# A change to a kernel

A Trainium2 kernel in raw Bass. Each change is traced through the code before it is run; then its result is given, and at the end why.

## The inputs

From the reference program:

~~~python
D_MODEL = 2048
BATCH = 1
SEQ = 256
DEPTH = 2
BRANCH_W = D_MODEL // 2
N_BRANCH = 4
CHUNK = 64
EPS = 1e-6
GDN_HEADS = 8
GDN_DK = BRANCH_W // GDN_HEADS
GDN_CONV = 4
GDN_QKV = 3 * BRANCH_W
HGRN_HEADS = 8
HGRN_DK = BRANCH_W // HGRN_HEADS
S5_GROUP = 16
S5_GROUPS = BRANCH_W // S5_GROUP
S5_STATE = 64
RET_HEADS = 8
RET_DK = BRANCH_W // RET_HEADS
ROPE_BASE = 10000.0
MAX_START = 4096
GATE_COLS = N_BRANCH * D_MODEL
SPLIT_SIZES = (GDN_QKV, GDN_HEADS, GDN_HEADS, BRANCH_W,
               BRANCH_W, BRANCH_W, BRANCH_W, BRANCH_W,
               BRANCH_W, BRANCH_W,
               BRANCH_W, BRANCH_W, BRANCH_W, BRANCH_W,
               GATE_COLS)
N_IN = sum(SPLIT_SIZES)
kernel_name = 'hybrid_gdn_hgrn2_s5_retention_gated_merge'
~~~

The reference program's inputs, by name, type and shape:

~~~text
x: float32 [1, 256, 2048]
positions: int32 [1, 256]
norm_w: float32 [2, 2048]
w_in: float32 [2, 2048, 22544]
gdn_conv_w: float32 [2, 3072, 4]
gdn_a_log: float32 [2, 8]
gdn_dt_bias: float32 [2, 8]
gdn_norm_w: float32 [2, 128]
hgrn_lb_logits: float32 [2, 1024]
hgrn_norm_w: float32 [2, 128]
s5_lambda_re: float32 [2, 64, 64]
s5_lambda_im: float32 [2, 64, 64]
s5_log_dt: float32 [2, 64]
s5_b_re: float32 [2, 64, 64, 16]
s5_b_im: float32 [2, 64, 64, 16]
s5_c_re: float32 [2, 64, 16, 64]
s5_c_im: float32 [2, 64, 16, 64]
s5_d: float32 [2, 1024]
s5_glu_w: float32 [2, 1024, 1024]
s5_glu_b: float32 [2, 1024]
w_branch: float32 [2, 4, 1024, 2048]
w_out: float32 [2, 2048, 2048]
final_norm_w: float32 [2048]
~~~

## The kernel

This version passes the check below. Parts that the changes do not touch are left out, as marked.

~~~python
import math
from contextlib import ExitStack
import numpy as np
import concourse.bass as bass
from concourse import mybir
P = 128
D_MODEL, SEQ, DEPTH = 2048, 256, 2
BRANCH_W = D_MODEL // 2
UNITS = BRANCH_W // P
KT = D_MODEL // P
KB = BRANCH_W // P
EPS = 1e-6
# ... lines 13 to 64 left out
GA_N, GB_N, HA_N, RA_N, SA_N = 20, 4, 11, 5, 4
# ... lines 66 to 103 left out
def trunk_kernel(nc, A, out):
# ... lines 105 to 108 left out
    with ctx:
# ... lines 110 to 113 left out
        def sem(name):
            return ctx.enter_context(nc.semaphore(name))
# ... lines 116 to 137 left out
        ident, upto, neg_upto, after, mask_dt, mask_ds = (sq[:, a, :] for a in range(6))
# ... lines 139 to 177 left out
        gk, gq, gv = (mix[:, n, :] for n in range(3))
        gate_s = mix[:, :, :].rearrange("p (a b) n -> p a (b n)", a=2)
        gcols = sb("gcols", [P, NCOL])
        g_later = in_work(2, P)
        g_bc = sq[:, 2, :]
        dec_t = in_work(3, P)
        dec_s = in_work(2, P)
        gnorm = sb("gnorm", [P, 4])
        gfac = sb("gfac", [P, 12])
        am = sb("am", [P, 2, P])
        kx = in_work(P)
        xm = [in_work(2, P) for n in range(2)]
# ... lines 190 to 205 left out
        g_o, r_o = xm
# ... lines 207 to 221 left out
        assert work_at[0] == 2 * UNITS * SEQ
        rope_at, rope_n, rms = (v.rearrange("p a n -> p (a n)") for v in (rr, vb, vn))
        def y_parts(c):
            hi = (y_parts_b[:, 0], y_parts_b[:, 1], y_parts_a[:, 2],
                  y_parts_c[:, 4096:6144].rearrange("p (u n) -> p u n", u=UNITS))[c]
            return hi, y_parts_a[:, N_BRANCH if c == 2 else c]
        def y_whole(c):
            return zs if c == 2 else yT[:, c]
        PJ = [bank("PJ0"), bank("PJ1")]
        GA, GB, HA, RA = (bank(n) for n in ("GA", "GB", "HA", "RA"))
        S2 = ctx.enter_context(nc.psum_tensor("S2", [P, 2, 512], f32))
        SA, SB = S2[:, 0, :], S2[:, 1, :]
        x_banks = (GA, HA, SA, SB, RA, PJ[1])
        gate_banks = ((SB, HA), (PJ[0], PJ[1]))
        branch_banks = ((GA, GB), (SA, RA))
        turn_banks = (SB, HA, GA, GB)
        out_banks = ((PJ[0], PJ[1]), (SA, RA))
        squares_in, consts_in, x_in, pos_in, x_out = (
            sem("squares_in"), sem("consts_in"), sem("x_in"), sem("pos_in"), sem("x_out"))
        s5_in, s5_act, s5_dve = sem("s5_in"), sem("s5_act"), sem("s5_dve")
        vec_in, ab_in, params_in, params_used = sem("vec_in"), sem("ab_in"), sem("params_in"), sem("params_used")
        raw_full = [sem(f"raw_full{s}") for s in range(RING)]
        raw_used = [sem(f"raw_used{s}") for s in range(RING)]
        hi_ready, split_used = sem("hi_ready"), sem("split_used")
        h_hi_ready = sem("h_hi_ready")
        y_hi_ready, y_lo_ready = sem("y_hi_ready"), sem("y_lo_ready")
        ret_in = sem("ret_in")
        bc_in, bc_used, bc_padded = sem("bc_in"), sem("bc_used"), sem("bc_padded")
        vec_rowsT, vec_ready = sem("vec_rowsT"), sem("vec_ready")
        s5_rows_ready, s5_rowsT, s5_par_ready = sem("s5_rows_ready"), sem("s5_rowsT"), sem("s5_par_ready")
        x_scaled, x_half, x_summed, x_weighed, final_ready, final_act, final_w_in = (
            sem("x_scaled"), sem("x_half"), sem("x_summed"), sem("x_weighed"), sem("final_ready"), sem("final_act"),
            sem("final_w_in"))
        diag_ready, sq_ready, ms_ready, rms_ready, h_ready = (
            sem("diag_ready"), sem("sq_ready"), sem("ms_ready"), sem("rms_ready"), sem("h_ready"))
        turned, turn_hi, turn_lo = sem("turned"), sem("turn_hi"), sem("turn_lo")
        ab_hi, ab_split, ab_staged, ab_projected = (
            sem("ab_hi"), sem("ab_split"), sem("ab_staged"), sem("ab_projected"))
        ab_written, ab_ready, act_p, dve_p = sem("ab_written"), sem("ab_ready"), sem("act_p"), sem("dve_p")
        g_ready, gc_written, cols_ready = sem("g_ready"), sem("gc_written"), sem("cols_ready")
        pj_read = sem("pj_read")
        ga_w, ga_r = sem("ga_written"), sem("ga_read")
        gb_w, gb_r = sem("gb_written"), sem("gb_read")
# ... lines 265 to 271 stand in the diff
        g_ms_ready, g_rs_ready = sem("g_ms_ready"), sem("g_rs_ready")
        h_ms_ready, h_rs_ready = sem("h_ms_ready"), sem("h_rs_ready")
        r_var_ready, r_rs_ready = sem("r_var_ready"), sem("r_rs_ready")
        hsig_staged, hsig_used = sem("hsig_staged"), sem("hsig_used")
        hq_staged, hv_staged, hgrn_used = sem("hq_staged"), sem("hv_staged"), sem("hgrn_used")
        rope_staged, roped, rv_staged, ret_used = (
            sem("rope_staged"), sem("roped"), sem("rv_staged"), sem("ret_used"))
        u_staged, s5_used = sem("u_staged"), sem("s5_used")
        phase_rounded, phase_ready, sincos_ready, x_re_im_ready = (
            sem("phase_rounded"), sem("phase_ready"), sem("sincos_ready"), sem("x_re_im_ready"))
        gz_staged, hz_staged, rz_staged = sem("gz_staged"), sem("hz_staged"), sem("rz_staged")
        units_done = sem("units_done")
        gelu_hi_done, gelu_split, glu_sig, glu_done = (
            sem("gelu_hi_done"), sem("gelu_split"), sem("glu_sig"), sem("glu_done"))
        gated, mixed = sem("gated"), sem("mixed")
        rope_ready, rope_done = sem("rope_ready"), sem("rope_done")
        W = A["w_in"].rearrange("l (k p) n -> l p k n", p=P)
        WB = A["w_branch"].rearrange("l c (k p) n -> l c p k n", p=P)
        WO = A["w_out"].rearrange("l (k p) n -> l p k n", p=P)
        WG = A["s5_glu_w"].rearrange("l (k p) n -> l p k n", p=P)
        XV = A["x"].rearrange("b (a p) n -> (b p) a n", p=P)
        OV = out.rearrange("b (a p) n -> (b p) a n", p=P)
        block = ctx.enter_context(nc.Block())
        @block.sync
        def _(sp):
            sp.dma_start(x_tok[:, 1, :], XV[:, 1, :]).then_inc(x_in, 16)
            sp.dma_start(sq[:, :, :], A["c_squares"]).then_inc(squares_in, 16)
            for l in range(DEPTH):
                r0 = l * RAW_USES
                def load(i, base, source):
                    sp.wait_ge(raw_used[i % RING], base + (i // RING + 1))
                    sp.dma_start(raw_w[i % RING][:, :, :], source.rearrange("l p k n -> (l p) k n")).then_inc(
                        raw_full[i % RING], 16)
                for u in range(UNITS):
                    base = r0 + u * USES
                    for i in range(HALVES):
                        if l == 0 and u == 0 and i == RING - 1:
                            for name, dst in (("c_masks", masks), ("c_cmask", cmask)):
                                sp.dma_start(dst[:, :, :], A[name]).then_inc(consts_in, 16)
                            for name, dst in (("c_cols", ccols), ("c_steps", steps), ("c_lsel", lsel)):
                                sp.dma_start(dst[:, :], A[name]).then_inc(consts_in, 16)
                            sp.dma_start(vn[:, :, :].rearrange("p a n -> p (a n)").bitcast(i32),
                                         A["positions"].to_broadcast([P, SEQ])).then_inc(pos_in, 16)
# ... lines 315 to 344 left out
        def _(pool):
            pool.sem_inc(pj_read, 2)
            pool.sem_inc(split_used, RING)
            for s in raw_used + [ga_r, gb_r, ha_r, ra_r, sa_r, gdn_qkv_used, hgrn_used, ret_used, s5_used,
# ... lines 349 to 365 left out
                for a, (b, m) in enumerate(((0, 0), (1, 1), (0, 1), (1, 0))):
                    nc.gpsimd.tensor_tensor(b_t[:, a], b_raw[:, b], scale[m], ALU.mult)
                cview = bc_pad[:, 2:4, :].rearrange("p n (g s) -> p n g s", g=2)
                for a in range(2):
                    nc.gpsimd.tensor_tensor(
                        cview[:, a], c_raw[:, a, :].unsqueeze(1).to_broadcast([P, 2, S5_STATE]),
                        cmask[:, a, :].rearrange("p (g s) -> p g s", g=2), ALU.mult)
                pool.drain()
                bview = bc_pad[:, 0:2, :].rearrange("p n (j g c) -> p n j g c", j=ST, g=2)
                for g in range(2):
                    rows_g = slice(64 * g, 64 * g + 64)
                    nc.gpsimd.tensor_tensor(bview[rows_g, 0, :, g, :], b_t[rows_g, 0], b_t[rows_g, 1],
                                            ALU.subtract)
                    nc.gpsimd.tensor_tensor(bview[rows_g, 1, :, g, :], b_t[rows_g, 2], b_t[rows_g, 3],
                                            ALU.add)
                pool.drain().then_inc(bc_padded, 1)
            for l in range(DEPTH):
                l1 = l + 1
                pool.wait_ge(params_used, l1)
                rows = [(V_NORM, A["norm_w"][ds(l, 1), :], 16), (V_LB0, A["hgrn_lb_logits"][0:1, :], 8),
                        (V_LB1, A["hgrn_lb_logits"][1:2, :], 8), (V_S5D, A["s5_d"][ds(l, 1), :], 8),
                        (V_GLUB, A["s5_glu_b"][ds(l, 1), :], 8), (V_GNW, A["gdn_norm_w"][ds(l, 1), :], 1),
                        (V_HNW, A["hgrn_norm_w"][ds(l, 1), :], 1)]
                for r, src, n in rows:
                    pool.dma_start(vec_rows[r:r + n, :], src.rearrange("l (t p) -> (l t) p", p=P)).then_inc(
                        vec_in, 16)
                if l == 0:
                    pool.wait_ge(ms_ready, 1)
                    nc.gpsimd.tensor_tensor(x_rs[:, :], x_rs[:, :], mhalf[:, 0:2], ALU.pow).then_inc(rms_ready, 1)
                pool.dma_start(w_ab[:, :].rearrange("p (k n) -> p k n", k=KT),
                               W[ds(l, 1), :, :, GAB:GAB + 2 * UNITS].rearrange(
                                   "l p k n -> (l p) k n")).then_inc(ab_in, 16)
                pool.dma_start(conv_w[:, :, :], A["gdn_conv_w"][ds(l, 1), :, :].rearrange(
                    "l (t p) k -> (l p) t k", p=P)).then_inc(params_in, 16)
                pool.dma_start(a_log[:, :], A["gdn_a_log"][ds(l, 1), :].to_broadcast([P, UNITS])).then_inc(
                    params_in, 16)
                pool.dma_start(dt_bias[:, :], A["gdn_dt_bias"][ds(l, 1), :].to_broadcast([P, UNITS])).then_inc(
                    params_in, 16)
                if l:
                    pool.wait_ge(ms_ready, l1)
                    nc.gpsimd.tensor_tensor(x_rs[:, :], x_rs[:, :], mhalf[:, 0:2], ALU.pow).then_inc(rms_ready, 1)
                else:
                    pool.wait_ge(consts_in, 16 * 5)
# ... lines 409 to 415 stand in the diff
                    nc.gpsimd.tensor_tensor(gnorm[:, :], gnorm[:, :], mhalf[:, 0:4], ALU.pow).then_inc(
                        gnorm_ready, 1)
                    pool.dma_start(ret_decay[:, :], A["c_ret"][:, ds(u, 1), :].rearrange(
                        "p a n -> p (a n)")).then_inc(ret_in, 16)
                    if n1 < DEPTH * UNITS:
                        s5_matrices(n1)
                    def inverse_root(ms):
                        nc.gpsimd.tensor_tensor(ms[:, 2:4], ms[:, 0:2], eps_p[:, :], ALU.add)
                        pool.drain()
                        nc.gpsimd.tensor_tensor(ms[:, 2:4], ms[:, 2:4], mhalf[:, 0:2], ALU.pow)
                        pool.drain()
                        return nc.gpsimd.tensor_scalar(ms[:, 2:4], ms[:, 2:4], math.sqrt(P), 1.0, ALU.mult, ALU.mult)
                    pool.wait_ge(h_ms_ready, n1)
                    inverse_root(h_ms).then_inc(h_rs_ready, 1)
                    pool.wait_ge(r_var_ready, n1)
                    nc.gpsimd.tensor_tensor(r_rs[:, :], r_rs[:, :], mhalf[:, 0:2], ALU.pow).then_inc(r_rs_ready, 1)
                    pool.wait_ge(g_ms_ready, n1)
                    inverse_root(g_ms)
                    pool.drain()
                    nc.gpsimd.tensor_tensor(g_ms[:, 2:4], g_ms[:, 2:4], gfac[:, 6:8], ALU.mult).then_inc(
                        g_rs_ready, 1)
            pool.wait_ge(ms_ready, DEPTH + 1)
            nc.gpsimd.tensor_tensor(x_rs[:, :], x_rs[:, :], mhalf[:, 0:2], ALU.pow).then_inc(rms_ready, 1)
        @block.scalar
        def _(act):
            A_ = nc.scalar.activation
            act.dma_start(x_tok[:, 0, :], XV[:, 0, :]).then_inc(x_in, 16)
            for n, name in enumerate(("s5_lambda_re", "s5_lambda_im")):
                act.dma_start(lam[:, n, :], A[name].rearrange("l (j g) p -> (l j) (g p)", g=2)).then_inc(s5_in, 16)
            act.dma_start(log_dt[:, :], A["s5_log_dt"].rearrange("l (j g) -> (l j) g", g=2)).then_inc(s5_in, 16)
            def square_x(c, a):
                return A_(gate_s[:, a, :], x_tok[:, a, c * WIDE:(c + 1) * WIDE], ACT.Square,
                          accum_out=x_sq[:, c, a:a + 1])
            act.wait_ge(x_in, 16 * 2)
            for c in range(CHUNKS):
                square_x(c, 0)
                act.drain()
            act.drain().then_inc(sq_ready, 2)
            act.wait_ge(s5_in, 16 * 3)
            A_(log_dt[:, :], log_dt[:, :], ACT.Exp).then_inc(s5_act, 1)
            def split_hi(i, s0, r0):
                act.wait_ge(split_used, s0 + (i + 1))
                act.wait_ge(raw_full[i % RING], r0 * 16 + 16 * (i // RING + 1))
                A_(w_hi[i % RING][:, :, :], raw_w[i % RING][:, :, :], ACT.Copy).then_inc(hi_ready, 1)
            for l in range(DEPTH):
                l1 = l + 1
                sl, rl = l * SPLITS, l * RAW_USES
                if l == 0:
                    split_hi(0, sl, rl)
                    act.wait_ge(s5_dve, 1)
                    A_(s5_rows[:, 0, :], lam_t[:, 0, :], ACT.Exp)
                    A_(lam_t[:, 2, :], lam_t[:, 0, :], ACT.Tanh, scale=0.5)
                for i in range(KT // 2):
# ... lines 469 to 471 left out
                    for j in range(2):
                        k = 2 * i + j
                        last = A_(h_hi[:, k, :], x_banks[i % XBANKS][:, j * SEQ:(j + 1) * SEQ], ACT.Copy,
# ... lines 475 to 477 left out
                A_(w_abp[:, 0:KT * 2 * UNITS], w_ab[:, :], ACT.Copy).then_inc(ab_hi, 1)
# ... lines 479 to 484 left out
                def phases(n):
                    for j in range(ST):
                        A_(s5_re[:, j, :], steps[:, :], ACT.Copy, scale=s5_par[:, 1, n * ST + j:n * ST + j + 1])
                    act.drain()
                    A_(s5_im, s5_re, ACT.Copy, bias=MAGIC).then_inc(phase_rounded, 1)
                def sines(n):
                    act.wait_ge(phase_ready, n + 1)
                    A_(s5_sin, s5_re, ACT.Sin, scale=-SIN_TURN)
                    A_(s5_cos, s5_re, ACT.Sin, scale=SIN_TURN / 2)
                    act.drain()
                def cosines():
                    A_(s5_cos, s5_cos, ACT.Square, scale=math.sqrt(2.0))
                    act.drain()
                    A_(s5_cos, s5_cos, ACT.Copy, scale=-1.0, bias=1.0).then_inc(sincos_ready, 1)
                def gate_logits():
                    act.wait_ge(ab_projected, l1)
                    A_(abT, RA[0:2 * UNITS, 0:SEQ], ACT.Copy).then_inc(ab_staged, 1)
                def gate_exps():
                    act.wait_ge(dve_p, l1)
                    A_(lb_t[:, 0:2, :], lb_t[:, 0:2, :], ACT.Exp)
                    A_(gate_t[:, 0], ab[:, :, 0:UNITS], ACT.Exp, scale=-1.0)
                    A_(gate_t[:, 2], gate_t[:, 2], ACT.Exp, scale=-1.0)
                    act.wait_ge(params_in, 16 * PAR_DMAS * l1)
                    A_(a_log[:, :], a_log[:, :], ACT.Exp)
                    act.drain()
                    A_(gate_t[:, 2], gate_t[:, 2], ACT.Ln, bias=1.0).then_inc(act_p, 1)
                def rope_sines():
                    act.wait_ge(rope_ready, 1)
                    A_(rope_sin[:, :], rms, ACT.Sin, scale=SIN_TURN)
                    A_(rope_cos[:, :], rms, ACT.Sin, scale=SIN_TURN / 2)
                    act.drain()
                    A_(rope_cos[:, :], rope_cos[:, :], ACT.Square, scale=math.sqrt(2.0))
                    act.drain().then_inc(rope_done, 1)
                for u in range(UNITS):
                    n = l * UNITS + u
                    n1 = n + 1
                    s0, r0 = sl + u * HALVES, rl + u * USES
                    ga0, gb0 = n * GA_N, n * GB_N
                    ha0, sa0, cv0 = n * HA_N, n * SA_N, n * 3
                    def projected(b):
                        act.wait_ge(split_used, s0 + (2 * b + 2 + RING))
                        return PJ[b % 2][:, 0:SEQ]
                    def ahead(i):
# ... lines 528 to 538 stand in the diff
                        A_((gk, gq, gv)[m], src, ACT.Copy, scale=tap(m, CONV - 1)).then_inc(pj_read, 1)
                    def tap(m, k):
                        part = (1, 0, 2)[m]
                        return conv_w[:, ds(u + part * UNITS, 1), k:k + 1].rearrange("p a b -> p (a b)")
                    def silu_conv(m, square=None):
                        act.wait_ge(conv_summed, cv0 + (m + 1))
                        t = (gk, gq, gv)[m]
                        last = A_(t, t, ACT.Silu)
                        if square is not None:
                            act.drain()
                            last = A_(square, t, ACT.Square)
                        last.then_inc(conv_done, 1)
                    def square_sums(src, ms, scale):
                        for a in range(2):
                            last = A_(junk[:, a, :], src[:, a * P:(a + 1) * P], ACT.Square,
                                      scale=scale[a], accum_out=ms[:, a:a + 1])
                        return last
                    def gate_of(branch):
                        return yT[:, branch, ds(u, 1), :].rearrange("p a n -> p (a n)")
                    def copy_r(s):
                        act.wait_ge(ga_w, ga0 + (4 + 2 * (s - 1)))
                        A_(rr[:, :, :], GA[:, 0:2 * P], ACT.Copy).then_inc(ga_r, 1)
                    def values_back(val, staged, stage):
                        act.wait_ge(ra_w, n * RA_N + stage)
                        A_(val[:, :, :], RA[:, 0:2 * P], ACT.Copy).then_inc(ra_r, 1)
                        act.drain().then_inc(staged, 1)
                    def stage_rope(m, b):
                        src = projected(b)
                        A_(rx[m][:, :], src, ACT.Copy)
                        A_(rsw[m][0:64, :], src[64:128, :], ACT.Copy)
                        A_(rsw[m][64:128, :], src[0:64, :], ACT.Copy).then_inc(pj_read, 1)
                        act.drain().then_inc(rope_staged, 1)
                    def stage_bc():
                        act.wait_ge(sa_w, sa0 + 1)
                        A_(bc_T[:, :, :], SA, ACT.Copy).then_inc(sa_r, 1)
                    def stage_u():
                        act.wait_ge(s5_used, n1)
                        A_(s_u[:, :], projected(B_SU), ACT.Copy).then_inc(pj_read, 1)
                        act.drain().then_inc(u_staged, 1)
                    ahead(0)
                    if u == 0:
                        stage_u()
# ... lines 581 to 597 left out
                        act.wait_ge(gcols_ready, n1)
# ... lines 599 to 605 left out
                    else:
# ... lines 607 to 609 left out
                        act.wait_ge(gcols_ready, n1)
# ... lines 611 to 645 left out
                    A_(hv[:, :, :], projected(B_HI), ACT.Copy).then_inc(pj_read, 1)
# ... lines 647 to 661 left out
                    A_(rv[:, :, :], projected(B_RV), ACT.Copy).then_inc(pj_read, 1)
# ... lines 663 to 675 left out
                    for a in range(2):
                        last = A_(h_o[:, a, :], HA[:, a * P:(a + 1) * P], ACT.Copy, scale=h_ms[:, 2 + a:3 + a])
# ... lines 678 to 685 left out
                    act.wait_ge(ga_w, ga0 + 19)
                    square_sums(GA, g_ms, (gfac[:, 6:7], gfac[:, 7:8]))
# ... lines 688 to 692 left out
                    for a in range(2):
                        last = A_(g_o[:, a, :], GA[:, a * P:(a + 1) * P], ACT.Copy, scale=g_ms[:, 2 + a:3 + a])
                    last.then_inc(ga_r, 1)
# ... lines 696 to 707 left out
                def y_high(m):
                    hi = y_parts(MERGE_ORDER[m])[0]
                    src = y_whole(MERGE_ORDER[m])
                    for k in range(0, UNITS, 4):
                        last = A_(hi[:, k:k + 4, :], src[:, k:k + 4, :], ACT.Copy)
# ... lines 713 to 720 left out
                def turn_high(i):
                    act.wait_ge(turned, l * (KT // 2) + i + 1)
                    A_(h_hi[:, 2 * i:2 * i + 2, :], turn_banks[i % 4].rearrange("p (k n) -> p k n", k=2),
                       ACT.Copy).then_inc(turn_hi, 1)
# ... lines 725 to 728 left out
                A_(gelu_hi, yT[:, 2], ACT.Copy).then_inc(gelu_hi_done, 1)
# ... lines 730 to 788 left out
            for c in range(2):
                for a in range(2):
                    xv = x_tok[:, a, c * WIDE:(c + 1) * WIDE]
                    last = A_(xv, xv, ACT.Copy, scale=x_rs[:, a:a + 1])
                last.then_inc(final_act, 1)
        @block.vector
        def _(dve):
            TS, TT, STT = nc.vector.tensor_scalar, nc.vector.tensor_tensor, nc.vector.scalar_tensor_tensor
# ... lines 797 to 806 left out
            def reduce_turns(dst, angle, n_buf):
# ... lines 808 to 811 left out
                for c in (C1, C2, C3):
                    STT(angle, n_buf, -c, angle, ALU.mult, ALU.add)
# ... lines 814 to 827 left out
            def square_x(c, a, squares):
                xv = x_tok[:, a, c * WIDE:(c + 1) * WIDE]
                return STT(squares, xv, 1.0, xv, ALU.mult, ALU.mult, accum_out=x_sq[:, c, a:a + 1])
# ... lines 831 to 838 left out
            def mean_square(n):
                dve.wait_ge(sq_ready, 2 * n)
                STT(x_rs[:, :], x_sq[:, CHUNKS - 1, :], 1.0 / D_MODEL, x_part[:, :], ALU.mult, ALU.add).then_inc(
# ... lines 842 to 855 left out
            def s5_growth():
# ... lines 857 to 871 left out
                STT(L(8), L(2), 2.0, L(8), ALU.mult, ALU.mult)
# ... lines 873 to 902 left out
            def s5_params():
                dve.wait_ge(s5_rowsT, 1)
                CP(s5_par[:, :, 0:STATE_ROWS], GB[:, P:P + 4 * STATE_ROWS].rearrange("p (a n) -> p a n", a=4))
                dve.drain().then_inc(s5_par_ready, 1)
            def diagonal(n):
                dve.wait_ge(rms_ready, n)
                for a in range(2):
                    TS(am[:, a, :], ident, x_rs[:, a:a + 1], None, ALU.mult)
# ... lines 911 to 915 left out
            for l in range(DEPTH):
# ... lines 917 to 921 left out
                CP(vec[:, :], GB[:, 0:V_ROWS]).then_inc(vec_ready, 1)
# ... lines 923 to 928 left out
                def s5_phases(n):
                    dve.wait_ge(phase_rounded, n + 1)
                    STT(s5_re, s5_im, MAGIC, s5_re, ALU.subtract, ALU.subtract).then_inc(phase_ready, 1)
                for i in range(KT // 2):
                    dve.wait_ge(h_hi_ready, l * (KT // 2) + i + 1)
                    for j in range(2):
                        k = 2 * i + j
                        last = STT(h_lo[:, k, :], x_banks[i % XBANKS][:, j * SEQ:(j + 1) * SEQ],
# ... lines 937 to 947 left out
                def gate_sums():
# ... lines 949 to 960 left out
                    STT(gate_t[:, 2], gate_t[:, 1], -1.0, gate_t[:, 1], ALU.mult, ALU.max)
                    dve.drain().then_inc(dve_p, 1)
                def gate_steps():
# ... lines 964 to 969 left out
                    STT(gate_g[:, :, :], gate_t[:, 3], -1.0, a_log[:, :].unsqueeze(1).to_broadcast([P, 2, UNITS]),
                        ALU.mult, ALU.mult).then_inc(g_ready, 1)
                def bounds():
# ... lines 973 to 981 left out
                    STT(lb_t[:, 1, :], lb_t[:, 1, :], lsel[:, ds(l, 1)], lb_t[:, 0, :], ALU.mult, ALU.add)
# ... lines 983 to 996 left out
                for u in range(UNITS):
                    n = l * UNITS + u
                    n1 = n + 1
                    ga0, gb0, ha0 = n * GA_N, n * GB_N, n * HA_N
# ... lines 1001 to 1004 left out
                    def conv_taps(m):
                        dve.wait_ge(conv_staged, cv0 + (m + 1))
                        t = (gk, gq, gv)[m]
                        for k in range(CONV - 2, -1, -1):
                            last = STT(t, conv_in[m][:, k:k + SEQ], tap(m, k), t, ALU.mult, ALU.add)
# ... lines 1010 to 1015 left out
                    def level_mask(s, dst):
                        TT(dst[:, :, :], am[:, :, :], lower[:, s, :].unsqueeze(1).to_broadcast([P, 2, P]), ALU.mult)
                    def invert(s):
                        if s + 1 < LEVELS:
                            level_mask(s + 1, xm[(s + 1) % 2])
                        dve.wait_ge(ga_w, ga0 + (5 + 2 * (s - 1)))
                        first = 0 if s + 1 < LEVELS else 2
                        TT(tt[:, first:4, :].rearrange("p a n -> p (a n)"),
                           tt[:, first:4, :].rearrange("p a n -> p (a n)"), GA[:, first * P:4 * P], ALU.subtract)
                        dve.drain().then_inc(ga_r, 1)
# ... lines 1026 to 1077 left out
                    def finish(branch, bank_, weight):
# ... lines 1079 to 1081 left out
                        return STT(dst, bank_[:, 0:SEQ], vec[:, weight:weight + 1], dst, ALU.mult, ALU.mult)
                    def unit_gates():
                        dve.wait_ge(gdn_qkv_used, n1)
                        CP(gcols[:, :], unit_cols[:, ds(u, 1), :].rearrange("p a c -> p (a c)"))
                        for a in range(2):
                            TS(g_later[:, a, :], after, gate_g[:, a, ds(u, 1)], None, ALU.mult)
                        CP(g_bc, gate_g[:, 1, ds(u, 1)].to_broadcast([P, P]))
                        dve.drain().then_inc(gcols_ready, 1)
# ... lines 1090 to 1106 left out
                        ahead(3)
                        gate_columns()
                        unit_gates()
                        ahead(4)
                        conv_taps(1)
                        if n == 0:
                            s5_phases(0)
                        ahead(5)
                        bounds()
                        ahead(6)
                    else:
                        unit_gates()
                        ahead(0)
                        ahead(1)
                        dve.wait_ge(sincos_ready, n1)
                        s5_turn(0)
                        ahead(2)
                        s5_add(0)
                        conv_taps(0)
                        ahead(3)
                        ahead(4)
                        s5_turn(1)
                        conv_taps(1)
                        ahead(5)
                        s5_add(1)
                        ahead(6)
                    dve.wait_ge(gb_w, gb0 + 3)
                    TS(gnorm[:, :], GB[:, 0:4], EPS, None, ALU.add).then_inc(gb_r, 1)
                    dve.drain().then_inc(gsum_ready, 1)
                    dve.wait_ge(hsig_staged, n1)
                    dve.wait_ge(hgrn_used, n1)
                    lb0, lb1, lb2 = (lb[:, u, c:c + 1] for c in range(3))
                    TS(hf[:, :], hsig[:, 0, :], lb0, lb1, ALU.mult, ALU.add)
                    TS(hk[:, :], hsig[:, 0, :], lb2, lb0, ALU.mult, ALU.add)
                    dve.drain().then_inc(hsig_used, 1)
                    dve.wait_ge(gnorm_ready, n1)
                    TT(gfac[:, 0:2], gnorm[:, 0:2], gcols[:, C_BETA0:C_BETA1 + 1], ALU.mult)
                    TS(gfac[:, 6:8], gnorm[:, 2:4], DK_SCALE, None, ALU.mult)
                    dve.drain()
                    TT(gfac[:, 2:4], gfac[:, 0:2], gnorm[:, 0:2], ALU.mult)
                    dve.drain()
                    TS(gfac[:, 4:6], gfac[:, 2:4], -1.0, None, ALU.mult)
# ... lines 1149 to 1157 stand in the diff
                    dve.wait_ge(ga_w, ga0 + 2)
                    dve.wait_ge(dec_masked, n1)
                    TT(g_att[:, :, :].rearrange("p a n -> p (a n)"), GA[:, 0:3 * P],
                       dec_t[:, :, :].rearrange("p a n -> p (a n)"), ALU.mult)
                    dve.drain().then_inc(ga_r, 1)
                    ahead(8)
                    TT(tt[:, 0:2, :], ident.unsqueeze(1).to_broadcast([P, 2, P]), xm[0][:, :, :], ALU.subtract)
                    level_mask(1, xm[1])
                    dve.wait_ge(ga_w, ga0 + 3)
                    STT(tt[:, 2:4, :], GA[:, 0:2 * P].rearrange("p (a n) -> p a n", a=2), -1.0,
                        ident.unsqueeze(1).to_broadcast([P, 2, P]), ALU.mult, ALU.add)
                    dve.drain().then_inc(ga_r, 1)
                    if u:
                        s5_scan(0)
                        ahead(9)
                        s5_scan(1)
                        ahead(10)
                        invert(1)
                        dve.wait_ge(hq_staged, n1)
                        h_scores(0)
                        ahead(11)
                        h_scores(1)
                        ahead(12)
                        invert(2)
                        h_scores(2)
                        ahead(13)
                        h_scores(3)
                        ahead(14)
                    else:
                        if n == 0:
                            dve.wait_ge(sincos_ready, n1)
                            s5_turn(0)
                            ahead(9)
                            s5_add(0)
                        else:
                            s5_turn(1)
                            ahead(9)
                            s5_add(1)
                        ahead(10)
                        invert(1)
                        dve.wait_ge(hq_staged, n1)
                        h_scores(0)
                        if n == 0:
# ... lines 1201 to 1239 left out
                    dve.wait_ge(gb_w, gb0 + 4)
                    for a in range(2):
                        last = TS(vb[:, a, :], GB[:, a * P:(a + 1) * P], gfac[:, a:a + 1], None, ALU.mult)
                    last.then_inc(gb_r, 1)
# ... lines 1244 to 1252 left out
                    dve.wait_ge(ga_w, ga0 + 16)
                    CP(vn[:, 0, :], GA[:, 0:P])
                    dve.drain().then_inc(ga_r, 1)
# ... lines 1256 to 1266 left out
                    dve.wait_ge(ga_w, ga0 + 17)
                    STT(vt[:, :], GA[:, 0:P], gfac[:, 5:6], vb[:, 1, :], ALU.mult, ALU.add)
                    dve.drain().then_inc(ga_r, 1)
# ... lines 1270 to 1276 left out
                    dve.wait_ge(ga_w, ga0 + 18)
                    CP(vn[:, 1, :], GA[:, 0:P])
                    dve.drain().then_inc(ga_r, 1)
# ... lines 1280 to 1286 left out
                    STT(yT[:, 2, ds(u, 1), :].rearrange("p a n -> p (a n)"), s_u[:, :],
# ... lines 1288 to 1290 left out
                    dve.wait_ge(ga_w, ga0 + 20)
                    dve.wait_ge(gz_staged, n1)
                    finish(0, GA, V_GNW).then_inc(ga_r, 1)
# ... lines 1294 to 1399 left out
            for a in range(2):
                last = STT(x_tok[:, a, n], x_tok[:, a, n], x_rs[:, a:a + 1], final_w[:, n], ALU.mult, ALU.mult)
            last.then_inc(final_ready, 1)
        @block.tensor
        def _(pe):
            def MM(o, w, m, start=True, stop=True):
                return nc.tensor.matmul(o, w, m, start=start, stop=stop)
            TR = nc.tensor.transpose
            pe.wait_ge(squares_in, 16)
            def three_pass(o, w, k, h, first, last):
                (wh, wl), (mh, ml) = w(k), h(k)
                MM(o, wh, mh, first, False)
                MM(o, wh, ml, False, False)
                return MM(o, wl, mh, False, last)
            for l in range(DEPTH):
# ... lines 1415 to 1417 left out
                MM(GB[:, 0:V_ROWS], vec_rows[:, :], ident[0:V_ROWS, 0:V_ROWS]).then_inc(vec_rowsT, 1)
                pe.wait_ge(diag_ready, l1)
                x0 = l * (KT // 2)
                def scale_x(i):
                    if i >= XBANKS:
                        pe.wait_ge(h_ready, x0 + (i - XBANKS + 1))
                    for j in range(2):
                        for a in range(2):
                            last = MM(x_banks[i % XBANKS][:, j * SEQ + a * P:j * SEQ + (a + 1) * P],
                                      x_tok[:, a, (2 * i + j) * P:(2 * i + j + 1) * P], am[:, a, :])
# ... lines 1428 to 1431 left out
                def s5_rows_turn():
                    pe.wait_ge(s5_rows_ready, 1)
                    for a in range(4):
                        last = MM(GB[:, P + a * STATE_ROWS:P + (a + 1) * STATE_ROWS], s5_rows[:, a, :],
                                  ident[0:STATE_ROWS, 0:STATE_ROWS])
# ... lines 1437 to 1442 left out
                            lambda k: (w_abp[:, k * AB:k * AB + P], w_abp[:, (KT + k) * AB:(KT + k) * AB + P]), k,
                            lambda k: (h_hi[:, k, :], h_lo[:, k, :]), k == 0, k == KT - 1)
                    last.then_inc(ab_projected, 1)
                def ab_turn():
                    pe.wait_ge(ab_staged, l1)
                    for a in range(2):
                        last = MM(RA[:, SEQ + a * AB:SEQ + (a + 1) * AB], abT[:, a * P:(a + 1) * P], ident[0:AB, 0:AB])
                    last.then_inc(ab_written, 1)
                def gate_sums():
                    pe.wait_ge(g_ready, l1)
                    MM(RA[:, 0:2 * UNITS], upto, gate_g[:, :, :].rearrange("p a u -> p (a u)"))
                    MM(RA[:, 2 * UNITS:3 * UNITS], after, gate_g[:, 0, :]).then_inc(gc_written, 1)
                for u in range(UNITS):
                    n = l * UNITS + u
                    n1 = n + 1
                    pj0, ga0, gb0, ha0 = n * NB, n * GA_N, n * GB_N, n * HA_N
                    ra0, sa0, cv0 = n * RA_N, n * SA_N, n * 3
                    r0 = rl + u * USES
                    def project(i):
                        b, h = i // 2, i % 2
                        o = PJ[b % 2]
                        if h == 0:
                            pe.wait_ge(pj_read, pj0 + (b + 1))
                        def is_split(j):
                            pe.wait_ge(raw_used[j % RING], r0 + (j // RING + 2))
                        is_split(i)
                        for k in range(HALF):
                            if u == 0 and b == 0 and k % 2 == 0:
                                pe.wait_ge(h_ready, x0 + (h * HALF + k) // 2 + 1)
                            last = three_pass(o[:, 0:SEQ], lambda k: (w_hi[i % RING][:, k, :], w_lo[i % RING][:, k, :]),
                                              k, lambda k: (h_hi[:, h * HALF + k, :], h_lo[:, h * HALF + k, :]),
                                              h == 0 and k == 0, h == 1 and k == HALF - 1)
                        last.then_inc(split_used, 1)
                    def gdn_bank(stage):
                        pe.wait_ge(ga_r, ga0 + (stage + 1))
                    def g_decay_t():
                        pe.wait_ge(cols_ready, l1)
                        pe.wait_ge(gcols_ready, n1)
                        pe.wait_ge(gb_r, gb0 + 1)
                        for a in range(2):
                            MM(GB[:, a * P:(a + 1) * P], g_later[:, a, :], upto)
                        MM(GB[:, 2 * P:3 * P], g_bc, upto).then_inc(gb_w, 1)
# ... lines 1485 to 1491 stand in the diff
                        pe.wait_ge(gb_r, gb0 + 3)
                        for m, t in enumerate((gk2, gq2)):
                            for a in range(2):
                                last = MM(GB[:, 2 * m + a:2 * m + a + 1], t[:, a * P:(a + 1) * P], ones[:, 0:1])
# ... lines 1496 to 1504 stand in the diff
                        for a in range(2):
                            last = TR(GB[:, a * P:(a + 1) * P], gv[:, a * P:(a + 1) * P], ident)
                        last.then_inc(gb_w, 1)
                    def g_gram_q():
                        gdn_bank(1)
                        MM(GA[:, 0:2 * P], gk[:, 0:P], gq)
                        MM(GA[:, 2 * P:3 * P], gk[:, P:2 * P], gq[:, P:2 * P]).then_inc(ga_w, 1)
# ... lines 1512 to 1518 stand in the diff
                        for a in range(2):
                            last = MM(GA[:, a * P:(a + 1) * P], xm[s % 2][:, a, :], tt[:, 2 + a, :])
                        last.then_inc(ga_w, 1)
                    def g_txt(s):
                        gdn_bank(4 + 2 * (s - 1))
                        for a in range(2):
                            if s + 1 < LEVELS:
                                MM(GA[:, a * P:(a + 1) * P], rr[:, a, :], tt[:, a, :])
                            last = MM(GA[:, (2 + a) * P:(3 + a) * P], tt[:, a, :], rr[:, a, :])
                        last.then_inc(ga_w, 1)
                    def g_new0():
                        gdn_bank(15)
                        MM(GA[:, 0:P], tt[:, 2, :], vb[:, 0, :]).then_inc(ga_w, 1)
                    def g_cross():
                        gdn_bank(16)
                        MM(GA[:, 0:P], kx[:, :], vn[:, 0, :]).then_inc(ga_w, 1)
                    def g_new1():
                        gdn_bank(17)
                        MM(GA[:, 0:P], tt[:, 3, :], vt[:, :]).then_inc(ga_w, 1)
                    def attend(o, att, val):
                        MM(o[:, 0:P], att[:, 0, :], val[:, 0, :])
                        MM(o[:, P:2 * P], att[:, 1, :], val[:, 0, :], True, False)
                        return MM(o[:, P:2 * P], att[:, 2, :], val[:, 1, :], False, True)
                    def to_channels(o, src, used):
                        TR(o[:, 0:P], src[:, 0, :], ident).then_inc(used, 1)
                        return TR(o[:, P:2 * P], src[:, 1, :], ident)
                    def g_out():
                        gdn_bank(18)
                        attend(GA, g_att, vn).then_inc(ga_w, 1)
                    def g_turn():
                        gdn_bank(19)
                        to_channels(GA, g_o, gdn_qkv_used).then_inc(ga_w, 1)
                    def s_turn():
                        pe.wait_ge(bc_padded, n1)
                        pe.wait_ge(sa_r, sa0 + 1)
                        for a in range(4):
                            last = TR(SA[:, a * P:(a + 1) * P], bc_pad[:, a, :], ident)
                        last.then_inc(sa_w, 1)
                    def s_bu(half):
                        pe.wait_ge(u_staged, n1)
                        pe.wait_ge(sa_r, sa0 + (2 + half))
                        for i in range(2):
                            j = 2 * half + i
                            rows_ = slice(32 * j, 32 * j + 32)
                            first = MM(S2[:, i, 0:SEQ], bc_T[rows_, 0, :], s_u[rows_, :])
                            if half == 0 and i == 0:
                                first.then_inc(bc_used, 1)
                            last = MM(S2[:, i, SEQ:2 * SEQ], bc_T[rows_, 1, :], s_u[rows_, :])
                        last.then_inc(sa_w, 1)
                    def s_cx():
                        pe.wait_ge(x_re_im_ready, n1)
                        pe.wait_ge(sa_r, sa0 + 4)
                        for j in range(ST):
                            rows_ = slice(32 * j, 32 * j + 32)
                            MM(SA[rows_, 0:SEQ], bc_T[:, 2, rows_], s5_p[:, j, :], True, False)
                            last = MM(SA[rows_, 0:SEQ], bc_T[:, 3, rows_], s5_q[:, j, :], False, True)
                        last.then_inc(sa_w, 1)
                    def h_pairs(stage):
# ... lines 1577 to 1580 left out
                        for a in range(2):
                            last = MM(HA[:, a * P:(a + 1) * P], hk[:, a * P:(a + 1) * P], hq[:, a * P:(a + 1) * P])
                        last.then_inc(ha_w, 1)
                    def h_cross():
                        pe.wait_ge(ha_r, ha0 + 9)
                        MM(HA[:, 0:P], hk[:, 0:P], hq[:, P:2 * P]).then_inc(ha_w, 1)
# ... lines 1587 to 1593 left out
                    def values(val, staged, stage):
                        pe.wait_ge(staged, n * 2 + 1)
                        pe.wait_ge(ra_r, ra0 + stage)
                        for a in range(2):
                            last = TR(RA[:, a * P:(a + 1) * P], val[:, a, :], ident)
                        last.then_inc(ra_w, 1)
                    def r_scores():
                        pe.wait_ge(roped, n1)
                        pe.wait_ge(ra_r, ra0 + 2)
                        MM(RA[:, 0:2 * P], rx[1][:, 0:P], rx[0][:, :])
                        MM(RA[:, 2 * P:3 * P], rx[1][:, P:2 * P], rx[0][:, P:2 * P]).then_inc(ra_w, 1)
# ... lines 1605 to 1715 left out
                def wide(i, banks, k0, hi, lo, first, last_k, half=False):
# ... lines 1717 to 1721 left out
                    for j, a in order:
# ... lines 1723 to 1725 left out
                        MM(banks[a][:, :], mh, wh, first and j == 0, False)
                        MM(banks[a][:, :], mh, wl, False, False)
                        last = MM(banks[a][:, :], ml, wh, False, last_k and j == 1)
# ... lines 1729 to 1743 left out
                def turn(i):
# ... lines 1745 to 1747 left out
                    for j in range(2):
                        for a in range(2):
                            last = TR(turn_banks[i % 4][:, j * SEQ + a * P:j * SEQ + (a + 1) * P],
                                      merged[:, a, (2 * i + j) * P:(2 * i + j + 1) * P], ident)
# ... lines 1752 to 1813 left out
~~~

## The check

Each version is built for the chip and then run in the instruction-level simulator with its race detector on. The run must end, and the outputs must be finite and agree with the reference within bounds. A version can fail by a data race, a semaphore race, a deadlock, NaN or inf, wrong values, a read of memory that it has not written, or a refusal by the build. The simulator fills memory that was never written with NaN and refuses most reads of bytes that still belong to an earlier tile.

## Change 1, to the kernel above

~~~diff
--- before.py
+++ after.py
@@ -265,7 +265,7 @@
         ha_w, ha_r = sem("ha_written"), sem("ha_read")
         ra_w, ra_r = sem("ra_written"), sem("ra_read")
         sa_w, sa_r = sem("sa_written"), sem("sa_read")
-        gcols_ready, dec_raised, dec_masked = sem("gcols_ready"), sem("dec_raised"), sem("dec_masked")
+        gcols_ready, dec_masked = sem("gcols_ready"), sem("dec_masked")
         conv_staged, conv_summed, conv_done = sem("conv_staged"), sem("conv_summed"), sem("conv_done")
         gdn_qkv_used = sem("gdn_qkv_used")
         gsum_ready, gnorm_ready = sem("gsum_ready"), sem("gnorm_ready")
@@ -409,7 +409,7 @@
                     s5_matrices(0)
                 for u in range(UNITS):
                     n1 = l * UNITS + u + 1
-                    pool.wait_ge(dec_raised, n1)
+                    pool.wait_ge(gb_w, n * GB_N + 2)
                     nc.gpsimd.tensor_tensor(dec_t[:, 0:3:2, :], dec_t[:, 0:3:2, :],
                                             upto.unsqueeze(1).to_broadcast([P, 2, P]), ALU.mult).then_inc(dec_masked, 1)
                     pool.wait_ge(gsum_ready, n1)
@@ -528,11 +528,11 @@
                         split_hi(i + RING, s0, r0)
                     def decays_t():
                         act.wait_ge(gb_w, gb0 + 1)
-                        A_(dec_t[:, 0:3:2, :], GB[:, 0:2 * P].rearrange("p (a n) -> p a n", a=2), ACT.Exp).then_inc(dec_raised, 1)
+                        A_(dec_t[:, 0:3:2, :], GB[:, 0:2 * P].rearrange("p (a n) -> p a n", a=2), ACT.Exp)
                         A_(dec_t[:, 1, :], GB[:, 2 * P:3 * P], ACT.Exp, bias=gcols[:, C_SUF0:C_SUF0 + 1]).then_inc(gb_r, 1)
                     def decays_s():
                         act.wait_ge(gb_w, gb0 + 2)
-                        A_(dec_s[:, :, :], GB[:, 0:2 * P].rearrange("p (a n) -> p a n", a=2), ACT.Exp).then_inc(gb_r, 1)
+                        A_(dec_s[:, :, :], GB[:, 0:2 * P].rearrange("p (a n) -> p a n", a=2), ACT.Copy).then_inc(gb_r, 1)
                     def stage_conv(b, m):
                         src = projected(b)
                         A_(conv_in[m][:, CONV - 1:], src, ACT.Copy)
@@ -1149,9 +1149,9 @@
                     dve.wait_ge(ga_w, ga0 + 1)
                     dve.wait_ge(gb_r, gb0 + 3)
                     for a in range(2):
-                        STT(am[:, a, :], GA[:, a * P:(a + 1) * P], gfac[:, 2 + a:3 + a], dec_s[:, a, :],
+                        STT(am[:, a, :], GA[:, 2 * a * P:(2 * a + 1) * P], gfac[:, 2 + a:3 + a], dec_s[:, a, :],
                             ALU.mult, ALU.mult)
-                    TT(kx[:, :], GA[:, 2 * P:3 * P], dec_t[:, 1, :], ALU.mult).then_inc(ga_r, 1)
+                    TT(kx[:, :], GA[:, P:2 * P], dec_t[:, 1, :], ALU.mult).then_inc(ga_r, 1)
                     dve.drain()
                     level_mask(0, xm[0])
                     ahead(7)
@@ -1485,7 +1485,7 @@
                     def g_decay_s():
                         pe.wait_ge(gb_r, gb0 + 2)
                         for a in range(2):
-                            last = MM(GB[:, a * P:(a + 1) * P], upto, g_later[:, a, :])
+                            last = TR(GB[:, a * P:(a + 1) * P], dec_t[:, 2 * a, :], ident)
                         last.then_inc(gb_w, 1)
                     def g_norms():
                         pe.wait_ge(conv_done, cv0 + 2)
@@ -1496,9 +1496,8 @@
                         last.then_inc(gb_w, 1)
                     def g_gram_k():
                         gdn_bank(0)
-                        for a in range(2):
-                            MM(GA[:, a * P:(a + 1) * P], gk[:, a * P:(a + 1) * P], gk[:, a * P:(a + 1) * P])
-                        MM(GA[:, 2 * P:3 * P], gk[:, 0:P], gk[:, P:2 * P]).then_inc(ga_w, 1)
+                        MM(GA[:, 0:2 * P], gk[:, 0:P], gk)
+                        MM(GA[:, 2 * P:3 * P], gk[:, P:2 * P], gk[:, P:2 * P]).then_inc(ga_w, 1)
                     def g_values():
                         pe.wait_ge(conv_done, cv0 + 3)
                         pe.wait_ge(gb_r, gb0 + 4)
@@ -1512,7 +1511,7 @@
                     def g_first():
                         gdn_bank(2)
                         for a in range(2):
-                            last = MM(GA[:, a * P:(a + 1) * P], xm[0][:, a, :], ident)
+                            last = TR(GA[:, a * P:(a + 1) * P], xm[0][:, a, :], ident)
                         last.then_inc(ga_w, 1)
                     def g_tx(s):
                         gdn_bank(3 + 2 * (s - 1))
~~~

### Trace

1. The diff, in order.
 - Semaphores: `dec_raised` is removed.
 - Pool, per unit: the wait before the `dec_t[:, 0:3:2, :]` mask becomes `pool.wait_ge(gb_w, n * GB_N + 2)`.
 - Scalar `decays_t`: the first Exp loses its increment. `decays_s`: Exp becomes Copy from `GB[:, 0:2 * P]` into `dec_s`.
 - Vector: `am` reads GA at columns `2*a*P`; `kx` reads `GA[:, P:2 * P]`.
 - PE `g_decay_s`: `TR` of `dec_t[:, 2 * a, :]` replaces the matmul of `upto` with `g_later`.
 - PE `g_gram_k`: two matmuls replace three, in a new column layout.
 - PE `g_first`: matmul with `ident` becomes `TR`.

2. `dec_raised` removal. Its uses were the allocation, the Scalar increment and the Pool wait. All three are edited in the diff, and no other printed line names it.

3. Is the removed order Scalar Exp then Pool mask still carried? The intended chain is as follows. `decays_t` ends with `.then_inc(gb_r, 1)` on its second activation, taking gb_r to gb0+2. `g_decay_s` has `pe.wait_ge(gb_r, gb0 + 2)`, transposes, and increments gb_w to gb0+2. ScalarE's queue is strict FIFO, and the kernel relies throughout on one increment on the last of a run. For the right gb0, a Pool wait on gb0+2 would cover both the Exp and the PE read of the unmasked `dec_t`. What matters is therefore the number that Pool really waits for.

4. What is `n` in the Pool function? The unit loop reads:
 `for u in range(UNITS):`
 `n1 = l * UNITS + u + 1`
 `pool.wait_ge(gb_w, n * GB_N + 2)`
 It sets `n1` and not `n`. In Scalar, Vector and PE the loops say `n = l * UNITS + u`, but those are locals of other functions. In the Pool function the last binding before this line is `for r, src, n in rows:`. It runs inside `for l in range(DEPTH)`, and its last tuple is `(V_HNW, A["hgrn_norm_w"][ds(l, 1), :], 1)`, so n is left at 1. From that loop to the unit loop every line is printed: the `if l == 0:` block with `pool.wait_ge(ms_ready, 1)` and its `tensor_tensor`, the DMAs, the `if l:` branch, `pool.wait_ge(consts_in, 16 * 5)` and `s5_matrices(0)`. A call cannot rebind the caller's local, and none of those lines assigns n. No NameError arises either, since n is bound.

5. Values. With `GB_N = 4`, the wait is gb_w >= 1*4 + 2 = 6 in every trip:
 - l=0, u=0: intended 2, actual 6.
 - l=0, u=1: intended 6, actual 6.
 - l=0, u=7: intended 30, actual 6.
 - l=1, u=7: intended 62, actual 6.
 The first trip is too strict, the second is right, and later trips are too weak, because the value has already been passed.

6. Can gb_w reach 6 while Pool stands at unit 0? The incrementing places are `g_decay_t`, `g_decay_s`, `g_norms` and `g_values`, one each. That agrees with GB_N = 4 and with the waits gb0+1, +2, +3, +4 on Scalar and Vector. The turn of `vec_rows` into GB increments `vec_rowsT` instead. A preset of gb_w would break the gb0+1 meaning of `decays_t`. Unit 0 therefore takes it to at most 4, and values 5 and 6 need unit 1's `g_decay_t` and `g_decay_s`.

7. What does unit 1's `g_decay_t` need? It has `pe.wait_ge(gcols_ready, n1)` with n1 = 2. The increment is in Vector's `unit_gates`, `dve.drain().then_inc(gcols_ready, 1)`, called once per unit. The second call is at the head of Vector's trip u=1.

8. Can Vector reach trip u=1? In trip u=0 it meets `dve.wait_ge(dec_masked, n1)` with n1 = 1, just after `dve.wait_ge(ga_w, ga0 + 2)`. `dec_masked` is incremented only by the Pool `tensor_tensor` that follows the wait on gb_w >= 6. The printed lines show no other source for it. Vector therefore stays in unit 0.

9. The cycle closes. Pool waits for gb_w 6; PE cannot give 5 without gcols_ready 2; Vector cannot give that without dec_masked 1; Pool gives that only after gb_w 6. Pool also holds back `gnorm_ready`, for which Vector waits even earlier: `dve.wait_ge(gnorm_ready, n1)` precedes `gfac[:, 0:2]`. That `pow` stands after the same Pool wait, so Vector already stops there in unit 0. Step 8 named a later stop than the first one; the cycle is the same.

10. Could the order of PE calls, which is left out, rescue it? No order of them supplies gcols_ready 2, so the omission does not matter.

11. Remaining places: layout of `g_gram_k`. `MM(GA[:, 0:2 * P], gk[:, 0:P], gk)` gives k0k0 in columns 0..127 and k0k1 in 128..255; the second matmul gives k1k1 in 256..383. `am` reads columns 0 and 256, and `kx` reads 128..255. The blocks match, and 384 fp32 columns fit a 512-column bank.

12. `g_decay_s` and `decays_s`. `dec_t` slots 0 and 2 hold exp of the s-by-t sums, with `g_later` stationary and `upto` moving. The old form swapped the operands, which is exactly the transpose, so Copy after transposing an Exp is equal in value. `bank` and `in_work` are left out, so the dtypes cannot be read; other `TR` calls already go into GB, GA and SA in the same shape.

13. `g_first`. `MM(xm, ident)` computes the transpose of xm, as `TR` does. GA columns 0..255 are unchanged, and Vector's `STT` into `tt[:, 2:4]` reads the same ones.

14. Would a race show before the stop? In unit 0 Pool never touches `dec_t`, so the mask cannot collide with the new PE read. The too-weak waits from u=2 on could let Pool mask before Scalar's Exp or beside PE's transpose, but that stretch is never reached.

15. Weighing. The stale `n = 1` makes the first Pool unit wait need a count from unit 1, while unit 1 depends on that same Pool step. This holds on every schedule and comes before the possible later races on `dec_t`. The algebra of the other hunks closes. The forecast is a deadlock in the first unit of layer 0.

Verdict before the run: it deadlocks (chance of passing: 3 in 100).

### Result

The version deadlocked.

~~~text
DeadlockException: Deadlock detected!
simulate(): machine quiescent with 45 timeline(s) still parked — deadlock:
  core 0 I-14200: parked on SemWait { wait: SyncWait { sync_type: semaphore, id: 162, ant_name: Some("ga_read"), wait_mode: sem_ge_imm, wait_value: Some(2), wait_reg: None }, receive_overhead_ns: 29 }
  core 0 I-1956:
~~~

## Why change 1 failed

Another version passed the same check. Against the failing version:

~~~diff
--- before.py
+++ after.py
@@ -409,7 +409,7 @@
                     s5_matrices(0)
                 for u in range(UNITS):
                     n1 = l * UNITS + u + 1
-                    pool.wait_ge(gb_w, n * GB_N + 2)
+                    pool.wait_ge(gb_w, (n1 - 1) * GB_N + 2)
                     nc.gpsimd.tensor_tensor(dec_t[:, 0:3:2, :], dec_t[:, 0:3:2, :],
                                             upto.unsqueeze(1).to_broadcast([P, 2, P]), ALU.mult).then_inc(dec_masked, 1)
                     pool.wait_ge(gsum_ready, n1)
~~~

The rule comes from the code. Python keeps the last binding of `n`, and in the Pool function that is the tuple `(V_HNW, A["hgrn_norm_w"][ds(l, 1), :], 1)` of `for r, src, n in rows:`. The unit loop sets only `n1`, so `pool.wait_ge(gb_w, n * GB_N + 2)` asks for 1*4+2 = 6 in every trip.

Unit 0 raises gb_w four times at most. Counts 5 and 6 come from unit 1's `g_decay_t` and `g_decay_s`, and the former needs `gcols_ready` 2 from Vector. Vector is still in unit 0 at `dve.wait_ge(gnorm_ready, n1)`, and that increment stands behind Pool's wait. Vector thus never reaches `TT(kx[:, :], ...).then_inc(ga_r, 1)`. The reported I-14200, parked on `ga_read` at 2, is likely PE's `gdn_bank(1)` in `g_gram_q` of unit 0; the message does not name the engine.

The repair's `(n1 - 1) * GB_N + 2` gives 2 in the first unit and 62 in the last. It cures the fault: Pool gets the intended count, after Scalar's Exp and PE's transpose.

The code settles the chip case too: the same semaphore waits cannot be met there, so the kernel would hang (not run).

The trace in hindsight. The forecast was right, by the real cause. Steps 4 and 5 decided it: stale n = 1, wait value 6 against an intended 2. Steps 6 to 9 close the cycle. Recounted: 0*4+2 = 2, 7*4+2 = 30, 15*4+2 = 62, at most 4 increments in unit 0. Step 8 placed Vector's stop at `dve.wait_ge(dec_masked, n1)`, and step 9 moved it to the earlier `gnorm_ready`, which fits the parked `ga_read` 2. Step 12 left dtypes open because the allocations are left out; the passing repair keeps those transposes, so the check accepts them. The possible later races of step 14, from the too-weak waits, are absent in the passing version.

To carry over. When a wait is rewritten with another engine's index name, find that name's last binding inside the function where the wait now stands, and compute the wait value for the first trip, since a leftover loop or tuple variable raises no NameError.
